# A change to a kernel

A Trainium2 kernel in raw Bass. Each change is traced through the code before it is run; then its result is given, and at the end why.

## The inputs

From the reference program:

~~~python
D_MODEL = 1024
BATCH = 1
SEQ = 512
DEPTH = 1
DEC_BATCH = 1
DEC_SEQ = 1024
PAST_LEN = 128
GRID_W = 64
N_Q_HEADS = 16
N_KV_HEADS = 4
HEAD_DIM = 64
Q_BLOCK = 128
ROPE_THETA = 10000.0
AXIS_DIM = HEAD_DIM // 2
Q_WIDTH = N_Q_HEADS * HEAD_DIM
KV_WIDTH = N_KV_HEADS * HEAD_DIM
SSM_WIDTH = 512
SSM_GROUP = 16
N_SSM_GROUPS = SSM_WIDTH // SSM_GROUP
SSM_STATE = 64
N_DIRECTIONS = 2
STEP_MIN = 1e-3
STEP_MAX = 1e-1
D_FF = 4 * D_MODEL
EPS = 1e-6
IN_WIDTH = Q_WIDTH + 2 * KV_WIDTH + SSM_WIDTH + 2 * D_MODEL
SPLIT_POINTS = (
    Q_WIDTH,
    Q_WIDTH + KV_WIDTH,
    Q_WIDTH + 2 * KV_WIDTH,
    Q_WIDTH + 2 * KV_WIDTH + SSM_WIDTH,
    Q_WIDTH + 2 * KV_WIDTH + SSM_WIDTH + D_MODEL,
)
kernel_name = "hybrid_gated_s5_axial_gqa_encoder"
_drawn_inputs = setup_inputs
def setup_inputs(seed: int = 0) -> dict:
    key = jax.random.key(seed)
    ks = jax.random.split(key, 24)
    f32 = jnp.float32
    def normal(k, shape, scale):
        return jax.random.normal(k, shape, f32) * scale
    n_idx = jnp.arange(SSM_STATE, dtype=f32)
    lam_shape = (DEPTH, N_DIRECTIONS, N_SSM_GROUPS, SSM_STATE)
    return {
        "x_prompt": jax.random.normal(ks[0], (BATCH, SEQ, D_MODEL), f32),
        "x_sample": jax.random.normal(ks[1], (DEC_BATCH, DEC_SEQ, D_MODEL), f32),
        "norm_mix": 1.0 + normal(ks[2], (DEPTH, D_MODEL), 0.02),
        "w_in": normal(ks[3], (DEPTH, D_MODEL, IN_WIDTH), D_MODEL ** -0.5),
        "q_norm": 1.0 + normal(ks[4], (DEPTH, HEAD_DIM), 0.02),
        "k_norm": 1.0 + normal(ks[5], (DEPTH, HEAD_DIM), 0.02),
        "w_attn_proj": normal(ks[6], (DEPTH, Q_WIDTH, D_MODEL), Q_WIDTH ** -0.5),
        "ssm_lambda_re": -0.5 + normal(ks[7], lam_shape, 0.01),
        "ssm_lambda_im": math.pi * n_idx + normal(ks[8], lam_shape, 0.01),
        "ssm_log_step": jax.random.uniform(ks[9], (DEPTH, N_DIRECTIONS, N_SSM_GROUPS), f32,
                                           math.log(STEP_MIN), math.log(STEP_MAX)),
        "ssm_b_re": normal(ks[10], (DEPTH, N_DIRECTIONS, N_SSM_GROUPS, SSM_STATE, SSM_GROUP), SSM_GROUP ** -0.5),
        "ssm_b_im": normal(ks[11], (DEPTH, N_DIRECTIONS, N_SSM_GROUPS, SSM_STATE, SSM_GROUP), SSM_GROUP ** -0.5),
        "ssm_c_re": normal(ks[12], (DEPTH, N_DIRECTIONS, N_SSM_GROUPS, SSM_GROUP, SSM_STATE), SSM_STATE ** -0.5),
        "ssm_c_im": normal(ks[13], (DEPTH, N_DIRECTIONS, N_SSM_GROUPS, SSM_GROUP, SSM_STATE), SSM_STATE ** -0.5),
        "ssm_d": normal(ks[14], (DEPTH, SSM_WIDTH), 1.0),
        "w_glu_a": normal(ks[15], (DEPTH, SSM_WIDTH, D_MODEL), SSM_WIDTH ** -0.5),
        "w_glu_b": normal(ks[16], (DEPTH, SSM_WIDTH, D_MODEL), SSM_WIDTH ** -0.5),
        "w_out": normal(ks[17], (DEPTH, D_MODEL, D_MODEL), D_MODEL ** -0.5),
        "norm_mlp": 1.0 + normal(ks[18], (DEPTH, D_MODEL), 0.02),
        "w_ff1": normal(ks[19], (DEPTH, D_MODEL, D_FF), D_MODEL ** -0.5),
        "w_ff2": normal(ks[20], (DEPTH, D_FF, D_MODEL), D_FF ** -0.5),
    }
def setup_inputs(seed=0):
    import zlib
    import numpy as np
    out = dict(_drawn_inputs(seed))
    spreads = {}
    factors = {'norm_mix': 8.0, 'q_norm': 8.0, 'k_norm': 8.0, 'ssm_lambda_re': 8.0, 'norm_mlp': 3.251}
    for name, (base, spread) in spreads.items():
        noise = np.random.default_rng([zlib.crc32(name.encode()), seed]).standard_normal(out[name].shape)
        drawn = base * np.exp(spread * noise) if base else spread * noise
        out[name] = __import__('jax').numpy.asarray(drawn.astype(out[name].dtype))
    for name, factor in factors.items():
        out[name] = (out[name] * factor).astype(out[name].dtype)
    return out
~~~

## The kernel

This version passes the check below. Parts that the changes do not touch are left out, as marked.

~~~python
import math
from contextlib import ExitStack
import numpy as np
import concourse.bass as bass
from concourse import mybir
ALU = mybir.AluOpType
ACT = mybir.ActivationFunctionType
AX = mybir.AxisListType
F32 = mybir.dt.float32
F32R = mybir.dt.float32r
P = 128
D_MODEL = 1024
D_FF = 4096
HEAD = 64
NQ, NKV = 16, 4
LEN_A, LEN_B = 512, 1024
TOK = LEN_A + LEN_B
BLK = 512
NBLK = TOK // BLK
KD = D_MODEL // P
EPS = 1e-6
GRID_W = 64
ROPE_THETA = 10000.0
CHUNK = 8
GROUPS, GC, STATE = 32, 16, 64
LN_EXP = "natural_log_exp_and_others"
Q_T, K_T, V_T, U_T, GA_T, GS_T = 0, 8, 10, 12, 16, 24
PROJ_T = 32
def f32(ap):
    return ap.bitcast(F32)
def alone(eng, turn):
    eng.sem_inc(turn, 1)
def three_products(pe, out, whi, wlo, xhi, xlo, start, stop):
# ... lines 34 to 46 stand in the diff
        eps = sb("p1_eps", [P, 1])
        ones = sb("p1_ones", [P, P])
        w_raw = [sb(f"p1_wraw{s}", [P, KD, P]) for s in range(2)]
# ... lines 50 to 59 stand in the diff
        sq_used = sem("p1_sq_used")
        ln_done = sem("p1_ln_done")
        rs_ready = sem("p1_rs_ready")
        xhi_ready = sem("p1_xhi_ready")
        xlo_ready = sem("p1_xlo_ready")
        whi_ready = sem("p1_whi_ready")
        wlo_ready = sem("p1_wlo_ready")
# ... lines 67 to 317 stand in the diff
    with ExitStack() as ctx:
        sb = lambda name, shape, dt=F32: ctx.enter_context(nc.sbuf_tensor(name, shape, dt))
        sem = lambda name: ctx.enter_context(nc.semaphore(name))
        G = GROUPS
        lam = sb("s_lam", [P, 2, G])
        lstep = sb("s_lstep", [P, G])
        bb_in = sb("s_b", [P, 2, G, GC])
        cc = sb("s_c", [P, 2, G, GC])
        dd = sb("s_d", [GC, G])
        sign = sb("s_sign", [P, 1])
        ident = sb("s_ident", [P, P])
        half_pi = sb("s_half_pi", [P, 1])
        z = sb("s_z", [P, 2, G])
        tmp = sb("s_tmp", [P, 4, G])
        ang = sb("s_ang", [P, 2, G])
        mag = sb("s_mag", [P, G])
        ratio = sb("s_ratio", [P, G])
# ... lines 335 to 362 left out
        ps = ctx.enter_context(nc.psum_tensor("s_ps", [P, 8, BLK], F32))
        S_BANK, Y_BANK, W_BANK = 0, 4, 6
# ... lines 365 to 388 left out
        with nc.Block() as block:
            @block.sync
            def _(sp):
                for dst, src in ((lam, lam_d), (lstep, step_d), (bb_in, b_d), (cc, c_d), (dd, d_d),
                                 (sign, sign_d), (ident, ident_d)):
                    sp.dma_start(dst[:], src).then_inc(par_in, 16)
# ... lines 395 to 418 left out
            def _(act):
                act.wait_ge(par_in, 16 * 7)
                act.activation(lstep[:], lstep[:], ACT.Exp).then_inc(a_done, 1)
                act.wait_ge(angle_ready, 1)
                act.activation(mag[:], z[:, 0], ACT.Exp).then_inc(polar_ready, 1)
                act.activation(ratio[:], z[:, 0], ACT.Exp, scale=float(CHUNK)).then_inc(polar_ready, 1)
                act.activation(unit[:, 0, 1], ang[:, 0], ACT.Sin).then_inc(polar_ready, 1)
                act.activation(unit[:, 0, 0], ang[:, 1], ACT.Sin, scale=-1.0,
                               bias=half_pi[:, 0:1]).then_inc(polar_ready, 1)
                for h in range(2):
                    if h:
                        act.wait_ge(s_done, NB)
                    for i in range(2 * HALF // 4):
                        act.wait_ge(t_done, h * (2 * HALF // 4) + i + 1)
                        j, g0 = divmod(4 * i, HALF)
                        act.activation(in_w[:, j, g0:g0 + 4],
                                       ps[:, W_BANK + i % 2].rearrange("p (g c) -> p g c", g=4),
                                       ACT.Copy).then_inc(t_read, 1)
                    if h:
                        act.wait_ge(y_out[0], 16 * 2 * CHUNK)
                    for b in range(NB):
                        act.wait_ge(y_done, h * NB + b + 1)
                        act.activation(y[:, b * BATCH:(b + 1) * BATCH].rearrange("p (b g) k -> p b g k", b=2),
                                       ps[:, Y_BANK:Y_BANK + 2, 0:2 * NCH].rearrange("p b (g k) -> p b g k", g=2),
                                       ACT.Gelu_apprx_tanh).then_inc(y_ready, 1)
            @block.gpsimd
            def _(pool):
# ... lines 446 to 475 left out
            def _(dve):
# ... lines 477 to 491 left out
                pair = lambda t: (t[:, 0], t[:, 1])
# ... lines 493 to 555 left out
                for h in range(2):
# ... lines 557 to 575 left out
                    for i in range(HALF // 4):
                        g4 = slice(4 * i, 4 * i + 4)
                        view = lambda b: ps[0:GC, b].rearrange("p (g l c) -> p g l c", g=4, l=8)
# ... lines 579 to 589 left out
                    for b in range(NB):
# ... lines 591 to 615 left out
                        hr, hi = hs[b % 2]
# ... lines 617 to 628 left out
            def _(pe):
# ... lines 630 to 689 left out
        sb = lambda name, shape, dt=F32: ctx.enter_context(nc.sbuf_tensor(name, shape, dt))
        sem = lambda name: ctx.enter_context(nc.semaphore(name))
# ... lines 692 to 706 left out
        ps = ctx.enter_context(nc.psum_tensor("a_ps", [P, 8, BLK], F32))
# ... lines 708 to 713 left out
        stored = [sem(f"a_stored{s}") for s in range(2)]
# ... lines 715 to 724 left out
        ln_done = sem("a_ln_done")
# ... lines 726 to 790 left out
            def _(pool):
                pool.sem_inc(plo_done, QKP)
                with pool.Fori(0, STEPS // QKP) as i:
                    for s in range(QKP):
                        pool.wait_ge(phi_done, QKP * i + (s + 1))
                        pool.wait_ge(pv_done, QKP * i + (s + 1))
                        pool.tensor_tensor(p_lo[s][:], p32[s][:], f32(p_hi[s][:]),
                                           ALU.subtract).then_inc(plo_done, 1)
# ... lines 799 to 946 left out
def tail(nc, mix, proj, x_t, w_tail, gain, ones_d, y_t):
    with ExitStack() as ctx:
        sb = lambda name, shape, dt=F32: ctx.enter_context(nc.sbuf_tensor(name, shape, dt))
        sem = lambda name: ctx.enter_context(nc.semaphore(name))
# ... lines 951 to 957 left out
        w_raw = [sb(f"t_wraw{s}", [P, KD, P]) for s in range(2)]
        w_hi = [sb(f"t_whi{s}", [P, KD, P], F32R) for s in range(2)]
        w_lo = [sb(f"t_wlo{s}", [P, KD, P], F32R) for s in range(2)]
# ... lines 961 to 966 left out
        rs = sb("t_rs", [P, BLK])
        gn = sb("t_gain", [P, KD])
        eps = sb("t_eps", [P, 1])
        ones = sb("t_ones", [P, P])
        ps = ctx.enter_context(nc.psum_tensor("t_ps", [P, 8, BLK], F32))
        A_BANK, G_BANK, O_BANK, F1_BANK, F2_BANK, MEAN = 0, 2, 6, 0, 2, 4
        const_in = sem("t_const_in")
        eps_set = sem("t_eps_set")
        act_turn = sem("t_act_turn")
        w_in_s = [sem(f"t_w_in{s}") for s in range(2)]
# ... lines 977 to 982 left out
        whi_ready = sem("t_whi_ready")
        wlo_ready = sem("t_wlo_ready")
        summed = sem("t_summed")
# ... lines 986 to 994 left out
        sq_ready = sem("t_sq_ready")
        sq_used = sem("t_sq_used")
        ln_done = sem("t_ln_done")
        rs_ready = sem("t_rs_ready")
# ... lines 999 to 1009 left out
        with nc.Block() as block:
            @block.sync
            def _(sp):
# ... lines 1013 to 1061 left out
            def _(pool):
                pool.sem_inc(wlo_ready, 2)
                with pool.Fori(0, NBLK * TAIL_T // 2 + 1) as i:
                    for s in range(2):
                        pool.wait_ge(whi_ready, 2 * i + (s + 1))
                        pool.wait_ge(w_in_s[s], 16 * i + 16)
                        pool.tensor_tensor(w_lo[s][:], w_raw[s][:], f32(w_hi[s][:]),
                                           ALU.subtract).then_inc(wlo_ready, 1)
            @block.scalar
            def _(act):
# ... lines 1072 to 1083 left out
                with act.Fori(0, NBLK) as b:
                    act.preload_act_table(ACT.Sigmoid)
                    act.wait_ge(summed, b * TAIL_T + 2)
                    for c in range(6):
                        s = c % 2
                        act.wait_ge(mix_in[s], b * 48 + (c // 2 + 1) * 16)
                        dst = h_hi[:, 2 * c:2 * c + 2] if c < 4 else y_hi[:, 2 * c - 8:2 * c - 6]
# ... lines 1091 to 1106 left out
                    with act.Fori(0, KD // 2) as i:
                        for s in range(2):
# ... lines 1109 to 1112 left out
                            act.activation(h_hi[:, m], x1[:, m], ACT.Identity,
                                           scale=gn[:, bass.ds(m, 1)]).then_inc(hhi_ready, 1)
# ... lines 1115 to 1117 left out
                    for kind, q, j0 in SECT:
                        def pair(i, first=False):
                            for s in range(2):
                                j = 2 * i + (j0 + s)
                                f = 2 * i + (QUART * q + s)
                                if kind == "f1":
                                    act.wait_ge(summed, b * TAIL_T + j + 3)
                                    act.wait_ge(tsq_ready, b * (4 * QUART) + f + 1)
                                    act.activation(ta[s][:], ps[:, F1_BANK + s],
                                                   ACT.Relu).then_inc(relu_ready, 1)
                                w_high(b, j + 2, s)
                                if kind == "f1":
                                    if first and s == 0:
                                        act.wait_ge(sq_used, b * KD + KD + 2)
                                        act.activation(rs[:], ps[:, MEAN], ACT.Ln,
                                                       bias=eps[:, 0:1]).then_inc(ln_done, 1)
                                        act.wait_ge(ln_done, b + 1)
                                        act.activation(rs[:], rs[:], ACT.Exp,
                                                       scale=-0.5).then_inc(rs_ready, 1)
                                    act.wait_ge(t_ready, b * (4 * QUART) + f + 1)
                                    alone(act, act_turn)
                                    act.activation(a_hi[q % 2][:, 2 * i + s], tb[s][:],
                                                   ACT.Square).then_inc(ahi_ready, 1)
# ... lines 1141 to 1148 left out
            def _(dve):
# ... lines 1150 to 1153 left out
                for s_ in (merged32, mlo_ready, tsq_ready):
                    dve.sem_inc(s_, 1)
                dve.wait_ge(const_in, 32)
                with dve.Fori(0, NBLK) as b:
                    for c in range(6):
                        dst, hi = ((h_lo[:, 2 * c:2 * c + 2], h_hi[:, 2 * c:2 * c + 2]) if c < 4 else
                                   (y_lo[:, 2 * c - 8:2 * c - 6], y_hi[:, 2 * c - 8:2 * c - 6]))
                        dve.wait_ge(mixhi_ready, b * 6 + c + 1)
                        dve.tensor_tensor(dst, g_raw[c % 2][:], f32(hi), ALU.subtract).then_inc(mixlo_ready, 1)
                    with dve.Fori(0, KD // 2) as i:
                        for s in range(2):
                            mm = b * KD + 2 * i + s
                            dve.wait_ge(sg_ready, mm + 2)
                            dve.wait_ge(summed, b * TAIL_T + 4 * i + (2 * s + 3))
                            dve.wait_ge(mhi_ready, mm + 1)
                            dve.wait_ge(mlo_ready, mm + 1)
                            dve.tensor_tensor(ta[s][:], ps[:, A_BANK + s], sg[s][:, 0],
                                              ALU.mult).then_inc(merge_step, 1)
                            dve.wait_ge(sgb_ready, mm + 1)
                            dve.tensor_tensor(tb[s][:], ps[:, G_BANK + 2 * s], sgb[s][:],
                                              ALU.mult).then_inc(merge_step, 1)
                            dve.wait_ge(merge_step, mm * 3 + 8)
                            dve.tensor_tensor(tb[s][:], tb[s][:], sg[s][:, 1], ALU.mult).then_inc(merge_step, 1)
                            dve.wait_ge(merge_step, mm * 3 + 9)
                            dve.tensor_tensor(tc[s][:], ta[s][:], tb[s][:], ALU.add).then_inc(merged32, 1)
                            dve.wait_ge(mhi_ready, mm + 2)
                            dve.tensor_tensor(a_lo[0][:, 2 * i + s], tc[s][:], f32(a_hi[0][:, 2 * i + s]),
                                              ALU.subtract).then_inc(mlo_ready, 1)
                    with dve.Fori(0, KD // 2) as i:
                        for s in range(2):
                            m = 2 * i + s
                            dve.wait_ge(x1_in, b * 16 + 16)
                            dve.wait_ge(summed, b * TAIL_T + 2 * i + (S2 + s + 3))
                            dve.tensor_tensor(x1[:, m], ps[:, O_BANK + s], x1[:, m],
                                              ALU.add).then_inc(x1_ready, 1)
                            dve.wait_ge(hhi_ready, b * KD + m + 1)
                            dve.scalar_tensor_tensor(h_lo[:, m], x1[:, m], gn[:, bass.ds(m, 1)],
                                                     f32(h_hi[:, m]), ALU.mult,
                                                     ALU.subtract).then_inc(hlo_ready, 1)
                    for kind, q, j0 in SECT:
                        with dve.Fori(0, PAIRS) as i:
                            for s in range(2):
                                n = 2 * i + s
                                f = b * (4 * QUART) + 2 * i + (QUART * q + s)
                                if kind == "f1":
                                    if (q, s) == (0, 0):
                                        dve.wait_ge(rs_ready, b + 1)
                                    dve.wait_ge(relu_ready, f + 3)
                                    dve.wait_ge(ahi_ready, f + 1)
                                    dve.tensor_tensor(tb[s][:], ta[s][:], rs[:], ALU.mult).then_inc(t_ready, 1)
# ... lines 1204 to 1209 left out
                                    dve.tensor_tensor(a_lo[q % 2][:, n], tc[s][:], f32(a_hi[q % 2][:, n]),
                                                      ALU.subtract).then_inc(alo_ready, 1)
                                else:
                                    dve.wait_ge(summed, b * TAIL_T + 2 * i + (j0 + s + 3))
                                    if q:
                                        dve.wait_ge(f2_added, f - 5)
                                    dve.tensor_tensor(x1[:, n], ps[:, F2_BANK + s], x1[:, n],
                                                      ALU.add).then_inc(f2_added, 1)
            @block.tensor
            def _(pe):
                pe.sem_inc(summed, 2)
                pe.sem_inc(sq_used, 2)
                pe.wait_ge(const_in, 32)
                def weights(b, j):
                    pe.wait_ge(whi_ready, b * TAIL_T + j + 1)
                    pe.wait_ge(wlo_ready, b * TAIL_T + j + 3)
                def product(bank, s, x_hi, x_lo, k0=0, n=KD, each=None, done=True):
                    for k in range(n):
                        if each:
                            each(k)
                        mm = three_products(pe, ps[:, bank], w_hi[s][:, k0 + k], w_lo[s][:, k0 + k],
                                            x_hi[:, k], x_lo[:, k], k == 0, k == n - 1)
                    if done:
                        mm.then_inc(summed, 1)
                def add_square(b, k, s):
                    pe.wait_ge(sq_ready, b * KD + k + 1)
                    pe.matmul(ps[:, MEAN], ones[:], sgb[s][:], start=isinstance(k, int) and k == 0,
                              stop=isinstance(k, int) and k == KD - 1, skip_group_check=True).then_inc(sq_used, 1)
                with pe.Fori(0, NBLK) as b:
# ... lines 1239 to 1261 left out
                    for kind, q, j0 in SECT:
                        def pair(i, first=False):
                            for s in range(2):
                                n = b * (4 * QUART) + 2 * i + (QUART * q + s)
                                weights(b, 2 * i + (j0 + s))
                                if kind == "f1":
                                    pe.wait_ge(relu_ready, n + 1)
                                    product(F1_BANK + s, s, h_hi, h_lo, each=(
                                        lambda k: pe.wait_ge(hlo_ready, b * KD + k + 1))
                                        if first and s == 0 else None)
                                    if first and s == 0 and q == 0:
                                        add_square(b, KD - 2, 0)
                                        add_square(b, KD - 1, 1)
                                else:
                                    pe.wait_ge(f2_added, n + 1)
                                    product(F2_BANK + s, s, a_hi[q % 2], a_lo[q % 2], each=(
                                        lambda k: pe.wait_ge(alo_ready, b * (4 * QUART) + QUART * q + k + 3))
                                        if first and s == 0 else None)
                        pair(0, True)
                        with pe.Fori(1, PAIRS) as i:
                            pair(i)
def encoder_layer(nc, ap, y_t):
    scratch = lambda name, shape: nc.dram_tensor(name, shape, F32).ap()
# ... lines 1285 to 1292 stand in the diff
              mix[0:8].rearrange("t p n -> (t p) n").rearrange("(h d) n -> h d n", d=HEAD))
    tail(nc, mix, proj, ap["x_t"], ap["w_tail_t"], ap["norm_mlp_t"], ap["model_mean"], y_t)
def tiles(w):
    k, m = w.shape
    return w.reshape(k // P, P, m // P, P).transpose(2, 1, 0, 3)
def tail_stream(w_attn, w_glu_a, w_glu_b, w_out, w_ff1, w_ff2):
    attn, f1 = tiles(w_attn), tiles(w_ff1)
    glu = np.concatenate([tiles(w_glu_a), tiles(w_glu_b)], 2)
    f2 = tiles(w_ff2).reshape(KD, P, D_FF // P // QUART, QUART, P).transpose(2, 0, 1, 3, 4)
    parts = [np.stack([attn, glu], 1).reshape(2 * KD, P, KD, P), tiles(w_out)]
    parts += [f1[QUART * q:QUART * (q + 1)] if kind == "f1" else f2[q] for kind, q in MLP_ORDER]
    return np.ascontiguousarray(np.concatenate(parts + [attn[:1], glu[:1]], 0))
def token_order(length):
    return np.arange(length).reshape(length // CHUNK, CHUNK).T.reshape(-1)
def rope_tables():
    axis = HEAD // 2
    inv = (ROPE_THETA ** (-np.arange(0, axis, 2, dtype=np.float32) / np.float32(axis))).astype(np.float32)
    out = []
    for length in (LEN_A, LEN_B):
        t = token_order(length)
        ang = np.concatenate([(t // GRID_W)[None, :].astype(np.float32) * inv[:, None],
                              (t % GRID_W)[None, :].astype(np.float32) * inv[:, None]], 0)
        cos, sin = np.repeat(np.cos(ang), 2, 0), np.repeat(np.sin(ang), 2, 0)
        sin[0::2] *= -1
        out.append(np.tile(np.stack([cos, sin], 1), (2, 1, 1)))
    return np.ascontiguousarray(np.concatenate(out, 2).astype(np.float32))
def layouts(v):
    lay = np.ascontiguousarray
# ... lines 1321 to 1323 left out
    two = lambda a, b: np.stack([g(a), g(b)])
    return {
        "x_t": lay(x.reshape(NBLK, BLK, KD, P).transpose(0, 3, 2, 1)),
        "w_in_t": lay(tiles(g("w_in"))),
        "norm_mix_t": lay(g("norm_mix").reshape(KD, P).T),
        "norm_mlp_t": lay(g("norm_mlp").reshape(KD, P).T),
        "qk_gain": lay(np.tile(np.stack([g("q_norm"), g("k_norm")], 1), (2, 1))),
# ... lines 1331 to 1343 left out
def kernel(**inputs):
# ... lines 1345 to 1354 left out
    for start, length in ((0, LEN_A), (LEN_A, LEN_B)):
        part = y[start:start + length].reshape(CHUNK, length // CHUNK, D_MODEL).transpose(1, 0, 2)
        out.append(np.ascontiguousarray(part.reshape(1, length, D_MODEL)))
    return tuple(out)
~~~

## The check

Each version is built for the chip and then run in the instruction-level simulator with its race detector on. The run must end, and the outputs must be finite and agree with the reference within bounds. A version can fail by a data race, a semaphore race, a deadlock, NaN or inf, wrong values, a read of memory that it has not written, or a refusal by the build. The simulator fills memory that was never written with NaN and refuses most reads of bytes that still belong to an earlier tile.

## Change 1, to the kernel above

~~~diff
--- before.py
+++ after.py
@@ -34,13 +34,16 @@
     pe.matmul(out, whi, xhi, start=start, stop=False)
     pe.matmul(out, whi, xlo, start=False, stop=False)
     return pe.matmul(out, wlo, xhi, start=False, stop=stop)
-def project(nc, x_t, w_in, gain, ones_d, proj):
+SWAP = [i ^ 1 for i in range(32)]
+QK_T = V_T
+def project(nc, x_t, w_in, gain, ones_d, qk_gain, head_mean_d, tables_d, proj, roped):
     with ExitStack() as ctx:
         sb = lambda name, shape, dt=F32: ctx.enter_context(nc.sbuf_tensor(name, shape, dt))
         sem = lambda name: ctx.enter_context(nc.semaphore(name))
-        x = sb("p1_x", [P, NBLK, KD, BLK])
         x_hi = sb("p1_xhi", [P, NBLK, KD, BLK], F32R)
         x_lo = sb("p1_xlo", [P, NBLK, KD, BLK], F32R)
+        x_slot = [sb(f"p1_x{s}", [P, KD, BLK]) for s in range(2)]
+        x = [x_slot[b % 2] for b in range(NBLK)]
         sq = sb("p1_sq", [P, 2, BLK])
         rs = sb("p1_rs", [P, TOK])
         g = sb("p1_gain", [P, KD])
@@ -50,10 +53,17 @@
         w_hi = [sb(f"p1_whi{s}", [P, KD, P], F32R) for s in range(2)]
         w_lo = [sb(f"p1_wlo{s}", [P, KD, P], F32R) for s in range(2)]
         stage = [sb(f"p1_stage{s}", [P, TOK]) for s in range(2)]
+        table = x_slot[1][:].rearrange("p k n -> p (k n)")[:, 0:2 * TOK].rearrange("p (x n) -> p x n", x=2)
+        head_gain = sb("p1_head_gain", [P, 2])
+        hmean = sb("p1_hmean", [P, P])
+        head_rs, qn, sw = (sb(f"p1_{n}", [P, 2, BLK]) for n in ("head_rs", "qn", "sw"))
+        r_hi, r_lo = (sb(f"p1_{n}", [P, 2, BLK], F32R) for n in ("r_hi", "r_lo"))
         acc = ctx.enter_context(nc.psum_tensor("p1_acc", [P, 6, BLK], F32))
         mean = ctx.enter_context(nc.psum_tensor("p1_mean", [P, 2, BLK], F32))
+        MEAN_BANK = (0, 1, 1)
         const_in = sem("p1_const_in")
-        x_in = [sem(f"p1_x_in{b}") for b in range(NBLK)]
+        rope_in = sem("p1_rope_in")
+        x_in = [sem(f"p1_x_in{b}") for b in range(4 + NBLK)]
         w_in_s = [sem(f"p1_w_in{s}") for s in range(2)]
         eps_set = sem("p1_eps_set")
         sq_ready = sem("p1_sq_ready")
@@ -67,251 +77,244 @@
         summed = sem("p1_summed")
         evicted = sem("p1_evicted")
         stored = [sem(f"p1_stored{s}") for s in range(2)]
+        hsq_ready = sem("p1_hsq_ready")
+        hmean_ready = sem("p1_hmean_ready")
+        hln_done = sem("p1_hln_done")
+        hrs_ready = sem("p1_hrs_ready")
+        qn_ready = sem("p1_qn_ready")
+        sw_ready = sem("p1_sw_ready")
+        cos_ready = sem("p1_cos_ready")
+        sin_ready = sem("p1_sin_ready")
+        sum_ready = sem("p1_sum_ready")
+        hi_ready = sem("p1_hi_ready")
+        lo_ready = sem("p1_lo_ready")
+        roped_out = [sem(f"p1_roped_out{s}") for s in range(2)]
+        dve_turn = sem("p1_dve_turn")
+        QK_PAIRS = QK_T // 2
+        PAIRS_ = PROJ_T // 2
+        NQK = NBLK * QK_T
+        cols = lambda b: slice(b * BLK, (b + 1) * BLK)
+        def all_pairs(eng, pair):
+            pair(0, False, True)
+            with eng.Fori(1, QK_PAIRS) as i:
+                pair(i, True, True)
+            pair(QK_PAIRS, True, False)
+            with eng.Fori(QK_PAIRS + 1, PAIRS_ - 1) as i:
+                pair(i, False, False)
+            pair(PAIRS_ - 1, False, False)
+        def is_first(i):
+            return isinstance(i, int) and i == 0
+        def has(i, r, behind, own):
+            return own if r >= 0 else behind
         with nc.Block() as block:
             @block.sync
             def _(sp):
                 def load_w(m, s):
                     sp.dma_start(w_raw[s][:], w_in[m]).then_inc(w_in_s[s], 16)
-                for s in range(2):
-                    sp.sem_inc(stored[s], 16)
                 sp.dma_start(g[:], gain).then_inc(const_in, 16)
-                sp.dma_start(ones[:], ones_d).then_inc(const_in, 16)
-                sp.dma_start(x[:, 0], x_t[0]).then_inc(x_in[0], 16)
+                for j in range(4):
+                    sp.dma_start(x[0][:, 2 * j:2 * j + 2], x_t[0][:, 2 * j:2 * j + 2]).then_inc(x_in[j], 16)
+                    if j == 0:
+                        sp.dma_start(ones[:], ones_d).then_inc(const_in, 16)
                 load_w(0, 0)
                 load_w(1, 1)
-                for b in range(1, NBLK):
-                    sp.dma_start(x[:, b], x_t[b]).then_inc(x_in[b], 16)
-                def pair(i, more):
+                sp.dma_start(x[1][:], x_t[1]).then_inc(x_in[4], 16)
+                sp.dma_start(hmean[:], head_mean_d).then_inc(rope_in, 16)
+                sp.dma_start(head_gain[:], qk_gain).then_inc(rope_in, 16)
+                sp.wait_ge(xlo_ready, KD)
+                sp.dma_start(x[2][:], x_t[2]).then_inc(x_in[5], 16)
+                sp.wait_ge(xlo_ready, 2 * KD)
+                sp.dma_start(table, tables_d).then_inc(rope_in, 16)
+                def pair(i, behind, own):
                     for s in range(2):
-                        if more:
-                            sp.wait_ge(wlo_ready, 2 * i + s + 3)
+                        if not isinstance(i, int) or i < PAIRS_ - 1:
+                            sp.wait_ge(wlo_ready, 2 * i + (s + 1))
                             load_w(2 * i + s + 2, s)
-                        sp.wait_ge(evicted, 6 + 3 * (2 * i + s + 1))
+                        if behind:
+                            for b in range(NBLK):
+                                r = 3 * s + b - 6
+                                sp.wait_ge(lo_ready, 6 * i + (r + 1))
+                                for l, part in enumerate((r_hi, r_lo)):
+                                    dst = roped[l].rearrange("(t h) d n -> t (h d) n", h=2)
+                                    sp.dma_start(dst[2 * i - 2 + s][:, cols(b)],
+                                                 f32(part[:, r % 2])).then_inc(roped_out[r % 2], 16)
+                    for s in range(2) if not own else ():
+                        sp.wait_ge(evicted, 6 * i + (6 + 3 * s + 3))
                         sp.dma_start(proj[2 * i + s], stage[s][:]).then_inc(stored[s], 16)
-                with sp.Fori(0, PROJ_T // 2 - 1) as i:
-                    pair(i, True)
-                pair(PROJ_T // 2 - 1, False)
+                all_pairs(sp, pair)
                 for s in range(2):
-                    sp.wait_ge(stored[s], 16 * (PROJ_T // 2) + 16)
+                    sp.wait_ge(roped_out[s], 16 * NQK)
+                    sp.wait_ge(stored[s], 16 * (PAIRS_ - QK_PAIRS))
             @block.scalar
             def _(act):
                 act.preload_act_table_set(LN_EXP)
                 act.wait_ge(const_in, 32)
                 act.wait_ge(eps_set, 1)
+                def high(s, count):
+                    act.wait_ge(w_in_s[s], count)
+                    act.activation(w_hi[s][:], w_raw[s][:], ACT.Copy).then_inc(whi_ready, 1)
                 for b in range(NBLK):
-                    act.wait_ge(x_in[b], 16)
                     for k in range(KD):
-                        act.activation(x_hi[:, b, k], x[:, b, k], ACT.Identity,
+                        if b:
+                            act.wait_ge(x_in[3 + b], 16)
+                        else:
+                            act.wait_ge(x_in[k // 2], 16)
+                        act.activation(x_hi[:, b, k], x[b][:, k], ACT.Identity,
                                        scale=g[:, k:k + 1]).then_inc(xhi_ready, 1)
                         act.wait_ge(sq_used, b * KD + k + 1)
-                        act.activation(sq[:, k % 2], x[:, b, k], ACT.Square).then_inc(sq_ready, 1)
+                        act.activation(sq[:, k % 2], x[b][:, k], ACT.Square).then_inc(sq_ready, 1)
                     if b < 2:
-                        act.wait_ge(w_in_s[b], 16)
-                        act.activation(w_hi[b][:], w_raw[b][:], ACT.Copy).then_inc(whi_ready, 1)
+                        high(b, 16)
                     act.wait_ge(sq_used, 2 + (b + 1) * KD)
-                    act.activation(rs[:, b * BLK:(b + 1) * BLK], mean[:, b % 2], ACT.Ln,
+                    act.activation(rs[:, cols(b)], mean[:, MEAN_BANK[b]], ACT.Ln,
                                    bias=eps[:, 0:1]).then_inc(ln_done, 1)
                     act.wait_ge(ln_done, b + 1)
-                    act.activation(rs[:, b * BLK:(b + 1) * BLK], rs[:, b * BLK:(b + 1) * BLK],
+                    act.activation(rs[:, cols(b)], rs[:, cols(b)],
                                    ACT.Exp, scale=-0.5).then_inc(rs_ready, 1)
-                with act.Fori(1, PROJ_T // 2) as i:
-                    for s in range(2):
-                        act.wait_ge(w_in_s[s], 16 * i + 16)
-                        act.wait_ge(summed, 6 + 3 * (2 * i + s - 1))
-                        act.activation(w_hi[s][:], w_raw[s][:], ACT.Copy).then_inc(whi_ready, 1)
+                def pair(i, behind, own):
+                    first, last = is_first(i), isinstance(i, int) and i == PAIRS_ - 1
+                    for r in range(6):
+                        if has(i, r, behind, own):
+                            act.wait_ge(evicted, 6 * i + (6 + r + 1))
+                            if not first or r >= 2:
+                                act.wait_ge(hmean_ready, 6 * i + (r - 1))
+                            act.activation(sq[:, r % 2], stage[r // 3][:, cols(r % 3)],
+                                           ACT.Square).then_inc(hsq_ready, 1)
+                        k = r - 1
+                        if has(i, k, behind, own):
+                            act.wait_ge(hmean_ready, 6 * i + (k + 1))
+                            if not first or k >= 2:
+                                act.wait_ge(qn_ready, 6 * i + (k - 1))
+                            act.activation(head_rs[:, k % 2], mean[:, k % 2], ACT.Ln,
+                                           bias=eps[:, 0:1]).then_inc(hln_done, 1)
+                            act.wait_ge(hln_done, 6 * i + (k + 1))
+                            act.activation(head_rs[:, k % 2], head_rs[:, k % 2], ACT.Exp,
+                                           scale=-0.5).then_inc(hrs_ready, 1)
+                        k = r - 2
+                        if has(i, k, behind, own):
+                            act.wait_ge(sum_ready, 6 * i + (k + 1))
+                            if not first or k >= 2:
+                                act.wait_ge(roped_out[k % 2], 96 * i + 32 * (k // 2))
+                            act.activation(r_hi[:, k % 2], qn[:, k % 2], ACT.Copy).then_inc(hi_ready, 1)
+                        if r % 3 == 2 and not last:
+                            s = r // 3
+                            act.wait_ge(summed, 6 * i + (3 * s + 3))
+                            high(s, 16 * i + 32)
+                all_pairs(act, pair)
+            @block.gpsimd
+            def _(pool):
+                pool.wait_ge(rope_in, 48)
+                with pool.Fori(0, QK_PAIRS) as i:
+                    for r in range(6):
+                        pool.wait_ge(sw_ready, 6 * i + (r + 1))
+                        pool.tensor_tensor(sw[:, r % 2], sw[:, r % 2], table[:, 1, cols(r % 3)],
+                                           ALU.mult).then_inc(sin_ready, 1)
             @block.vector
             def _(dve):
                 dve.memset(eps[:], EPS).then_inc(eps_set, 1)
-                dve.sem_inc(wlo_ready, 2)
                 dve.sem_inc(evicted, 6)
-                def low(m, s):
-                    dve.wait_ge(whi_ready, m + 1)
+                def low(s, count):
+                    dve.wait_ge(whi_ready, count)
                     dve.tensor_tensor(w_lo[s][:], w_raw[s][:], f32(w_hi[s][:]),
                                       ALU.subtract).then_inc(wlo_ready, 1)
-                def evict(m, i, s, b):
-                    dve.wait_ge(summed, 6 + 3 * m + b + 1)
-                    if b == 0:
-                        dve.wait_ge(stored[s], 16 * i + 16)
-                    dve.tensor_tensor(stage[s][:, b * BLK:(b + 1) * BLK], acc[:, 3 * s + b],
-                                      rs[:, b * BLK:(b + 1) * BLK], ALU.mult).then_inc(evicted, 1)
                 dve.wait_ge(const_in, 32)
                 for b in range(NBLK):
                     for k in range(KD):
                         dve.wait_ge(xhi_ready, b * KD + k + 1)
-                        dve.scalar_tensor_tensor(x_lo[:, b, k], x[:, b, k], g[:, k:k + 1],
+                        dve.wait_ge(sq_ready, b * KD + k + 1)
+                        dve.scalar_tensor_tensor(x_lo[:, b, k], x[b][:, k], g[:, k:k + 1],
                                                  f32(x_hi[:, b, k]), ALU.mult,
                                                  ALU.subtract).then_inc(xlo_ready, 1)
-                    if b == 0:
-                        low(0, 0)
-                dve.wait_ge(rs_ready, NBLK)
-                def pair(i, more):
-                    for s in range(2):
-                        m = 2 * i + s
-                        if s == 0 or more:
-                            if s == 1:
-                                dve.wait_ge(w_in_s[0], 16 * i + 32)
-                            else:
-                                dve.wait_ge(w_in_s[1], 16 * i + 16)
-                            dve.wait_ge(summed, 3 * m + 6)
-                            low(m + 1, 1 - s)
-                        for b in range(NBLK):
-                            evict(m, i, s, b)
-                with dve.Fori(0, PROJ_T // 2 - 1) as i:
-                    pair(i, True)
-                pair(PROJ_T // 2 - 1, False)
+                    if b < 2:
+                        low(b, b + 1)
+                dve.wait_ge(rope_in, 48)
+                def rope(i, r, kind):
+                    n, s, tok = 6 * i, r % 2, cols(r % 3)
+                    early = is_first(i) and r < 2
+                    dve.wait_ge(hrs_ready, n + (r + 1))
+                    if not early:
+                        dve.wait_ge(lo_ready, n + (r - 1))
+                    dve.scalar_tensor_tensor(qn[:, s], stage[r % 6 // 3][:, tok], head_gain[:, kind:kind + 1],
+                                             head_rs[:, s], ALU.mult, ALU.mult).then_inc(qn_ready, 1)
+                    dve.wait_ge(qn_ready, n + (r + 1))
+                    alone(dve, dve_turn)
+                    dve.stream_shuffle(sw[:, s], qn[:, s], SWAP).then_inc(sw_ready, 1)
+                    dve.wait_ge(sw_ready, n + (r + 1))
+                    dve.tensor_tensor(qn[:, s], qn[:, s], table[:, 0, tok], ALU.mult).then_inc(cos_ready, 1)
+                    dve.wait_ge(cos_ready, n + (r + 1))
+                    dve.wait_ge(sin_ready, n + (r + 1))
+                    dve.tensor_tensor(qn[:, s], qn[:, s], sw[:, s], ALU.add).then_inc(sum_ready, 1)
+                    dve.wait_ge(hi_ready, n + (r + 1))
+                    dve.tensor_tensor(r_lo[:, s], qn[:, s], f32(r_hi[:, s]), ALU.subtract).then_inc(lo_ready, 1)
+                def pair(i, behind, own, kinds=(0, 0)):
+                    first, last = is_first(i), isinstance(i, int) and i == PAIRS_ - 1
+                    for r in range(6):
+                        s, b = divmod(r, NBLK)
+                        dve.wait_ge(summed, 6 * i + (r + 1))
+                        if b == 0 and not own and not (isinstance(i, int) and i == QK_PAIRS):
+                            dve.wait_ge(stored[s], 16 * i - 16 * QK_PAIRS)
+                        if first:
+                            dve.wait_ge(rs_ready, min(r + 1, NBLK))
+                        dve.tensor_tensor(stage[s][:, cols(b)], acc[:, r], rs[:, cols(b)],
+                                          ALU.mult).then_inc(evicted, 1)
+                        if has(i, r - 2, behind, own):
+                            rope(i, r - 2, kinds[int(r >= 2)])
+                        if b == 2 and not last:
+                            low(s, 2 * i + (s + 3))
+                pair(0, False, True)
+                with dve.Fori(1, K_T // 2) as i:
+                    pair(i, True, True)
+                pair(K_T // 2, True, True, (0, 1))
+                pair(QK_PAIRS, True, False, (1, 1))
+                with dve.Fori(QK_PAIRS + 1, PAIRS_ - 1) as i:
+                    pair(i, False, False)
+                pair(PAIRS_ - 1, False, False)
             @block.tensor
             def _(pe):
                 pe.sem_inc(sq_used, 2)
-                pe.sem_inc(summed, 6)
                 pe.wait_ge(const_in, 32)
-                for b in range(NBLK):
-                    if b == 2:
-                        pe.wait_ge(ln_done, 1)
-                    for k in range(KD):
-                        pe.wait_ge(sq_ready, b * KD + k + 1)
-                        pe.matmul(mean[:, b % 2], ones[:], sq[:, k % 2], start=(k == 0),
-                                  stop=(k == KD - 1)).then_inc(sq_used, 1)
-                with pe.Fori(0, PROJ_T // 2) as i:
-                    for s in range(2):
-                        m = 2 * i + s
-                        pe.wait_ge(whi_ready, m + 1)
-                        pe.wait_ge(wlo_ready, m + 3)
-                        for b in range(NBLK):
+                def head_mean(i, k):
+                    pe.wait_ge(hsq_ready, 6 * i + (k + 1))
+                    if is_first(i) and k < 2:
+                        pe.wait_ge(rs_ready, (1, 3)[k])
+                    else:
+                        pe.wait_ge(hln_done, 6 * i + (k - 1))
+                    pe.matmul(mean[:, k % 2], hmean[:], sq[:, k % 2], start=True,
+                              stop=True).then_inc(hmean_ready, 1)
+                def pair(i, behind, own):
+                    first = is_first(i)
+                    for r in range(6):
+                        s, b = divmod(r, NBLK)
+                        if first and r < NBLK:
+                            if b == 2:
+                                pe.wait_ge(ln_done, 2)
+                            for k in range(KD):
+                                pe.wait_ge(sq_ready, b * KD + k + 1)
+                                pe.matmul(mean[:, MEAN_BANK[b]], ones[:], sq[:, k % 2], start=(k == 0),
+                                          stop=(k == KD - 1)).then_inc(sq_used, 1)
                             pe.wait_ge(xlo_ready, KD * (b + 1))
-                            pe.wait_ge(evicted, 3 * m + b + 1)
-                            for k in range(KD):
-                                mm = three_products(pe, acc[:, 3 * s + b], w_hi[s][:, k], w_lo[s][:, k],
-                                                    x_hi[:, b, k], x_lo[:, b, k], k == 0, k == KD - 1)
-                            mm.then_inc(summed, 1)
-SWAP = [i ^ 1 for i in range(32)]
-def rope_prep(nc, proj, gains_d, head_mean_d, tables_d, roped):
-    with ExitStack() as ctx:
-        sb = lambda name, shape, dt=F32: ctx.enter_context(nc.sbuf_tensor(name, shape, dt))
-        sem = lambda name: ctx.enter_context(nc.semaphore(name))
-        two = lambda name, dt=F32: [sb(f"r_{name}{s}", [P, TOK], dt) for s in range(2)]
-        raw, sq, rs, qn, sw = (two(n) for n in ("raw", "sq", "rs", "qn", "sw"))
-        hi, lo = two("hi", F32R), two("lo", F32R)
-        table = sb("r_table", [P, 2, TOK])
-        gains = sb("r_gains", [P, 2])
-        hmean = sb("r_hmean", [P, P])
-        eps = sb("r_eps", [P, 1])
-        ps = ctx.enter_context(nc.psum_tensor("r_ps", [P, 2, 4, BLK], F32))
-        NT = V_T
-        const_in = sem("r_const_in")
-        eps_set = sem("r_eps_set")
-        dve_turn = sem("r_dve_turn")
-        raw_in = [sem(f"r_raw_in{s}") for s in range(2)]
-        out_done = [sem(f"r_out_done{s}") for s in range(2)]
-        sq_ready = sem("r_sq_ready")
-        mean_ready = sem("r_mean_ready")
-        ln_done = sem("r_ln_done")
-        rs_ready = sem("r_rs_ready")
-        qn_ready = sem("r_qn_ready")
-        sw_ready = sem("r_sw_ready")
-        cos_ready = sem("r_cos_ready")
-        sin_ready = sem("r_sin_ready")
-        sum_ready = sem("r_sum_ready")
-        hi_ready = sem("r_hi_ready")
-        lo_ready = sem("r_lo_ready")
-        with nc.Block() as block:
-            @block.sync
-            def _(sp):
-                for s in range(2):
-                    sp.sem_inc(out_done[s], 16)
-                sp.dma_start(gains[:], gains_d).then_inc(const_in, 16)
-                sp.dma_start(hmean[:], head_mean_d).then_inc(const_in, 16)
-                sp.dma_start(table[:], tables_d).then_inc(const_in, 16)
-                for s in range(2):
-                    sp.dma_start(raw[s][:], proj[s]).then_inc(raw_in[s], 16)
-                def pair(i, more):
-                    for s in range(2):
-                        t = 2 * i + s
-                        if more:
-                            sp.wait_ge(qn_ready, t + 2)
-                            sp.dma_start(raw[s][:], proj[t + 2]).then_inc(raw_in[s], 16)
-                        sp.wait_ge(lo_ready, t + 2)
-                        for l, part in enumerate((hi, lo)):
-                            sp.dma_start(roped[l].rearrange("(t h) d n -> t (h d) n", h=2)[t],
-                                         f32(part[s][:])).then_inc(out_done[s], 16)
-                with sp.Fori(0, NT // 2 - 1) as i:
-                    pair(i, True)
-                pair(NT // 2 - 1, False)
-                for s in range(2):
-                    sp.wait_ge(out_done[s], NT * 16 + 16)
-            @block.scalar
-            def _(act):
-                act.preload_act_table_set(LN_EXP)
-                act.sem_inc(rs_ready, 1)
-                act.wait_ge(eps_set, 1)
-                with act.Fori(0, NT // 2) as i:
-                    for s in range(2):
-                        t = 2 * i + s
-                        act.wait_ge(raw_in[s], 16 * i + 16)
-                        act.wait_ge(mean_ready, 2 * i + (s + 1))
-                        act.activation(sq[s][:], raw[s][:], ACT.Square).then_inc(sq_ready, 1)
-                        act.wait_ge(mean_ready, t + 2)
-                        act.wait_ge(qn_ready, 2 * i + (s + 1))
-                        act.activation(rs[s][:].rearrange("p (b n) -> p b n", b=NBLK), ps[:, s, 0:NBLK],
-                                       ACT.Ln, bias=eps[:, 0:1]).then_inc(ln_done, 1)
-                        act.wait_ge(ln_done, t + 1)
-                        act.activation(rs[s][:], rs[s][:], ACT.Exp, scale=-0.5).then_inc(rs_ready, 1)
-                        act.wait_ge(sum_ready, t + 1)
-                        act.wait_ge(out_done[s], 32 * i + 16)
-                        act.activation(hi[s][:], qn[s][:], ACT.Copy).then_inc(hi_ready, 1)
-            @block.gpsimd
-            def _(pool):
-                pool.wait_ge(const_in, 48)
-                with pool.Fori(0, NT // 2) as i:
-                    for s in range(2):
-                        t = 2 * i + s
-                        pool.wait_ge(sw_ready, t + 1)
-                        pool.tensor_tensor(sw[s][:], sw[s][:], table[:, 1], ALU.mult).then_inc(sin_ready, 1)
-            @block.vector
-            def _(dve):
-                dve.memset(eps[:], EPS).then_inc(eps_set, 1)
-                for sem_ in (qn_ready, lo_ready):
-                    dve.sem_inc(sem_, 1)
-                dve.wait_ge(const_in, 48)
-                def pair(i, kind):
-                    for s in range(2):
-                        t = 2 * i + s
-                        dve.wait_ge(rs_ready, t + 2)
-                        dve.wait_ge(lo_ready, 2 * i + (s + 1))
-                        dve.scalar_tensor_tensor(qn[s][:], raw[s][:], gains[:, kind:kind + 1], rs[s][:],
-                                                 ALU.mult, ALU.mult).then_inc(qn_ready, 1)
-                        dve.wait_ge(qn_ready, t + 2)
-                        alone(dve, dve_turn)
-                        dve.stream_shuffle(sw[s][:], qn[s][:], SWAP).then_inc(sw_ready, 1)
-                        dve.wait_ge(sw_ready, t + 1)
-                        dve.tensor_tensor(qn[s][:], qn[s][:], table[:, 0], ALU.mult).then_inc(cos_ready, 1)
-                        dve.wait_ge(cos_ready, t + 1)
-                        dve.wait_ge(sin_ready, t + 1)
-                        dve.tensor_tensor(qn[s][:], qn[s][:], sw[s][:], ALU.add).then_inc(sum_ready, 1)
-                        dve.wait_ge(hi_ready, t + 1)
-                        dve.tensor_tensor(lo[s][:], qn[s][:], f32(hi[s][:]), ALU.subtract).then_inc(lo_ready, 1)
-                with dve.Fori(0, K_T // 2) as i:
-                    pair(i, 0)
-                pair(K_T // 2, 1)
-            @block.tensor
-            def _(pe):
-                pe.sem_inc(mean_ready, 1)
-                pe.wait_ge(const_in, 48)
-                with pe.Fori(0, NT // 2) as i:
-                    for s in range(2):
-                        pe.wait_ge(sq_ready, 2 * i + (s + 1))
-                        pe.wait_ge(rs_ready, 2 * i + (s + 1))
-                        for b in range(NBLK):
-                            mm = pe.matmul(ps[:, s, b], hmean[:], sq[s][:, b * BLK:(b + 1) * BLK],
-                                           start=True, stop=True)
-                        mm.then_inc(mean_ready, 1)
+                        if b == 0:
+                            pe.wait_ge(whi_ready, 2 * i + (s + 1))
+                            pe.wait_ge(wlo_ready, 2 * i + (s + 1))
+                        pe.wait_ge(evicted, 6 * i + (r + 1))
+                        for k in range(KD):
+                            mm = three_products(pe, acc[:, r], w_hi[s][:, k], w_lo[s][:, k],
+                                                x_hi[:, b, k], x_lo[:, b, k], k == 0, k == KD - 1)
+                        mm.then_inc(summed, 1)
+                        if first and r == 2:
+                            pe.wait_ge(rope_in, 48)
+                            head_mean(0, 0)
+                            head_mean(0, 1)
+                        elif not (first and r < 2) and has(i, r - 1, behind, own):
+                            head_mean(i, r - 1)
+                all_pairs(pe, pair)
 CH_A, CH_B = LEN_A // CHUNK, LEN_B // CHUNK
 NCH = CH_A + CH_B
 HALF = GROUPS // 2
 BATCH = 4
 TWO_PI = 2 * math.pi
 C1 = 6.28125
-C2 = float(np.float32(TWO_PI - C1).view(np.uint32) & np.uint32(0xfffff000)) * 0 + float(
-    (np.float32(TWO_PI - C1).view(np.uint32) & np.uint32(0xfffff000)).view(np.float32))
+C2 = float((np.float32(TWO_PI - C1).view(np.uint32) & np.uint32(0xfffff000)).view(np.float32))
 C3 = TWO_PI - C1 - C2
 ROUND = 1.5 * 2.0 ** 23
 def state_space(nc, proj, lam_d, step_d, b_d, c_d, d_d, sign_d, ident_d, mix):
@@ -1285,8 +1288,8 @@
     proj = scratch("proj_scratch", [PROJ_T, P, TOK])
     roped = scratch("roped_scratch", [2, NQ + NKV, HEAD, TOK])
     mix = scratch("mix_scratch", [12, P, TOK])
-    project(nc, ap["x_t"], ap["w_in_t"], ap["norm_mix_t"], ap["model_mean"], proj)
-    rope_prep(nc, proj, ap["qk_gain"], ap["head_mean"], ap["rope"], roped)
+    project(nc, ap["x_t"], ap["w_in_t"], ap["norm_mix_t"], ap["model_mean"], ap["qk_gain"],
+            ap["head_mean"], ap["rope"], proj, roped)
     state_space(nc, proj, ap["lam"], ap["log_step"], ap["ssm_b"], ap["ssm_c"], ap["ssm_d_t"],
                 ap["direction"], ap["identity"], mix)
     attention(nc, roped, proj, ap["identity"],
~~~

### Trace

**Step 1. The hunks.**
- `project` gains arguments; `x` shrinks from three blocks to two slots, `x = [slot0, slot1, slot0]`.
- `table` aliases `x_slot[1]`. New are `head_gain`, `hmean`, `head_rs`, `qn`, `sw`, `r_hi`, `r_lo`, `MEAN_BANK = (0, 1, 1)`, `rope_in`, six `x_in`, the `h*` semaphores and `roped_out`.
- Sync: split x0 load, delayed x2 and table loads, roped stores one pair behind, `proj` stores only for pairs 5..15.
- Scalar, vector and tensor: rope stages woven into the tile loop. GpSimd: new sine multiply.
- `rope_prep` is removed, `C2` shortened, and the call site changed.

**Step 2. Space and operands.** Bytes per partition: x_hi and x_lo 98304, slots 32768, sq 4096, rs 6144, weights 24576, stage 12288, head_rs/qn/sw 12288, r_hi/r_lo 8192, and 1068 for small tensors. The sum is 199724, below about 212992. PSUM is 6 + 2 = 8 banks. `table` needs 2*1536 = 3072 of 4096 words. The GpSimd operands `sw` and `table` are SBUF, as the Trainium skill's PSUM page requires of that engine.

**Step 3. Can slot reuse overwrite live x?** x2 goes to slot 0 after `sp.wait_ge(xlo_ready, KD)`. Readers of block 0 are the scalar Identity, the scalar Square and the vector subtract. The vector engine waits `xhi_ready` and the added `sq_ready, b * KD + k + 1` before each subtract, so xlo 8 covers all three. The table load waits for xlo 16, which covers block 1 likewise. Vector, tensor and gpsimd wait `rope_in, 48`, the total of its three DMAs.

**Step 4. Prologue progress.** `sq_used` starts at 2.
- Tensor: eight means of block 0, then xlo 8, whi 1, wlo 1, then product 0.
- Scalar issues `high(0, 16)` before waiting for sq_used 10, and vector then does `low(0, 1)`, so product 0 runs.
- Scalar at b=1, k=2 needs sq_used 11, given after product 0.
- Block 2 writes mean bank 1 after `ln_done, 2`, so block 1's Ln has read it.

No cycle appears. `head_mean(0,0)` waits rs_ready 1 and `head_mean(0,1)` waits 3, matching banks 0 and 1.

**Step 5. First pair.** Vector evicts r=0 and r=1 (evicted 7, 8), then r=2 and `rope(0, 0)`. Scalar at r=1 squares index 1 (hsq 2), then waits hmean 1. Tensor after product 2 does both head means, needing hsq 1 and 2, both already given. Ln and Exp give hrs 1 and rope 0 proceeds. Scalar r=2: evicted 9, square, Ln of 1, sum_ready 1, r_hi, summed 3, `high(0, 32)`. Vector `low(0, 3)` follows. Tensor r=3 uses tile 1, needing whi 2 and wlo 2, given in the prologue. Then head_mean(0,2) waits hsq 3 and hln 1. At r=4 and 5 come indices 3 and 4; pair 1 at r=0 does -1, which is index 5. None is skipped.

**Step 6. Can the delayed stores deadlock?** Scalar r_hi for k=2 in pair 0 waits roped_out[0] 32, the two stores of n=0. Sync issues them in its pair 1 after wlo 3, which vector gives at pair 0, r=2, right after rope 0. That precedes the need at r=4. Index n=3 needs n=1 stored: the same s=0 group. n=5 needs n=3 stored, behind wlo 4, given at pair 0, r=5 after rope 3. In pair 1, n=8 needs n=6 stored, behind wlo 5, given after rope 6; that needs w_in_s[0] 48, loaded by sync at the start of its pair 1. At pair 5, n=29 needs n=27, behind wlo 12 from pair 4, r=5. The order holds throughout.

**Step 7. Store counts.** Stores of the same parity before index 6i+k number 3i + k//2, each worth 32, giving `96 * i + 32 * (k // 2)`; for k=-1 or -2 it is 96i-32, also right. Can another increment satisfy the wait, the hazard the DMA page describes? The stores of n+2 need lo(n+2), which follows the full wait on n, so each wait is for everything issued. The final total is 15*32 = 480 = 16*30. The `stored` wait is 16 at i=6 and 160 at i=15, with a final 176 for 11 pairs.

**Step 8. Ring buffers.**
- `sq`: square n waits hmean n-1, so head mean n-2 has read it. The first two rely on sq_used 26.
- mean bank: hln n-1 covers Ln n-2.
- `head_rs`: qn_ready n-1 covers the reader n-2.
- `qn`, `sw`: stt n waits lo n-1, after sum, hi and lo of n-2. In-place steps each wait on qn, sw, cos, sin and hi.
- `r_lo`: written after hi_ready, itself behind the store wait.
- `stage`: evict n overwrites tile n-6, whose rope has already passed; hrs implies its Square and qn_ready its read.
- `acc`: product n waits evicted n+1, being evict n-6 plus the initial 6.

**Step 9. Weights.** Load of tile 2i+s+2 follows wlo 2i+s+1; `high` needs w_in 16i+32, exactly the i+2 loads in that slot, and summed 6i+3s+3. `low` waits whi 2i+s+3. Vector no longer waits on w_in itself; the whi chain carries it, since scalar waited before copying. At i=14 tiles 30 and 31 load, and pair 15 loads none.

**Step 10. Indices and gains.** For r=-2, `r % 6 // 3` = 1 and `r % 3` = 1; for -1 they are 1 and 2. Sync's r=-6..-1 writes tile 2i-2+s, columns b, parity r%2, matching n. Gain kinds: pair 4 uses (0,1), so its lagging pair-3 tiles use the q gain and tiles 8, 9 the k gain; pair 5 uses (1,1). GpSimd loops 5*6 = 30 times, equal to the shuffles.

**Step 11. Removed output.** `proj` tiles 0..9 are no longer written. The removed `rope_prep` was their visible reader. The proj reads in attention and state_space are in lines left out. `C2` loses only a term multiplied by 0.

**Step 12. Weighing.** No certain fault was found. The riskiest new access is the table load over `x_slot[1]`, closed by `sp.wait_ge(xlo_ready, 2 * KD)` with the added `sq_ready` wait; next are the lagging stores, closed by step 6. What remains is the unseen consumers of `proj` and the builder's handling of the new loop expressions. The forecast is a pass.

Verdict before the run: it passes the check (chance of passing: 87 in 100).

### Result

The version passed the check.

## Why change 1 passed

A near version deadlocked:

~~~text
DeadlockException: Deadlock detected!
simulate(): machine quiescent with 13 timeline(s) still parked — deadlock:
  Core 0: ACT waits for SP, SP waits for DVE, DVE waits for ACT.
  The program has branches, so an instruction said to be still to come may never run.
  Core 0: ACT is stuck at I-560 (Activation, kernel.py:198): p1_roped_out1 (Sem136) is 416 and must be >= 448. SP I-196 (DMACopy, kernel.py:139) would add 16, but comes 2 instructions after I-192, where SP is stuck; 3 more instructions would add to it.
  Core 0: SP is stuck at I-192 (DMACopy, kernel.py:143): p1_evicted (Sem121) is 38 and must be >= 39. DVE I-1032 (TensorTensor, kernel.py:258) would add 1, but c
~~~

From that version to this one:

~~~diff
--- before.py
+++ after.py
@@ -139,7 +139,7 @@
                                     sp.dma_start(dst[2 * i - 2 + s][:, cols(b)],
                                                  f32(part[:, r % 2])).then_inc(roped_out[r % 2], 16)
-                        if not own:
-                            sp.wait_ge(evicted, 6 * i + (6 + 3 * s + 3))
-                            sp.dma_start(proj[2 * i + s], stage[s][:]).then_inc(stored[s], 16)
+                    for s in range(2) if not own else ():
+                        sp.wait_ge(evicted, 6 * i + (6 + 3 * s + 3))
+                        sp.dma_start(proj[2 * i + s], stage[s][:]).then_inc(stored[s], 16)
                 all_pairs(sp, pair)
                 for s in range(2):
~~~

It could most easily have broken at pair 5, where lagging roped stores and the first `proj` stores share the sync queue. For index 29 (k = -1), the scalar engine waits for `roped_out[1]` at 96*5 - 32 = 448. That is fourteen odd-index stores of 32, the last being index 27, which sync issues in its s = 1 group.

In the near version the `proj` store stood inside the s loop, between the groups. After the s = 0 group, sync waited for `evicted` at 6*5 + 6 + 3 = 39. The message shows 38, so the vector engine had evicted r = 0 and r = 1 of pair 5. Likely it stood at `dve.wait_ge(hi_ready, n + (r + 1))` for index 29; the message says only that DVE waits for ACT. That increment follows the scalar instruction stuck with `p1_roped_out1` at 416, thirteen stores. The message prints this cycle: ACT, SP, DVE, ACT.

`for s in range(2) if not own else ():` puts the `proj` waits after both roped groups. Index 27's store then needs only wlo 12 and `lo_ready` 28, both given in pair 4. The scalar engine proceeds, r_hi of index 29 is made, and the third eviction brings `evicted` to 39. The deciding rule comes from the code: a wait on the sync queue holds back every store behind it.

On a chip. No chip run of this version is shown, and a pass in the simulator leaves that open.

The trace in hindsight. Step 6 decided it: it reached the right pair and the right indices ("n=29 needs n=27, behind wlo 12 from pair 4, r=5"). It did not say that the `evicted` waits for `proj` stores come after the s = 1 group, the fact that separates this version from the near one, so its closure is incomplete. Step 1 is false in "six `x_in`": `range(4 + NBLK)` makes 7, of which six are used. The other counts hold on recount, among them 199724 bytes, 480 and 176. Step 11 left the readers of `proj` in attention and state_space to unprinted lines; the pass settles that doubt, and the one about the new loop expressions, for the simulator only.

To carry over. When stores of an older stage lag on the queue that also carries a newer stage's stores, place every wait of the transition pair in queue order. Check that no newer wait stands before a store that its own producer chain still needs.
